# A change to a kernel

A Trainium2 kernel in Tile. Each change is traced through the code before it is run; then its result is given, and at the end why.

## The inputs

From the reference program:

~~~python
D_MODEL = 1024
BATCH = 1
SEQ = 1024
DEPTH = 1
GRID_W = 64
CTX_LEN = 256
D_MIX = D_MODEL
SSD_WIDTH = D_MIX // 2
SSD_HEADDIM = 64
SSD_HEADS = SSD_WIDTH // SSD_HEADDIM
SSD_GROUPS = 2
HEADS_PER_GROUP = SSD_HEADS // SSD_GROUPS
SSD_STATE = 128
SSD_CONV = 3
SSD_CHUNK = 128
XBC_WIDTH = SSD_WIDTH + 2 * SSD_GROUPS * SSD_STATE
FNET_WIDTH = D_MIX // 4
FNET_GROUPS = 4
FNET_GDIM = FNET_WIDTH // FNET_GROUPS
POOL_WINDOWS = (2, 4, 8, 16)
POOL_WIDTH = D_MIX // 4
POOL_GDIM = POOL_WIDTH // len(POOL_WINDOWS)
D_FF = 256 * ((8 * D_MODEL // 3 + 255) // 256)
FFN_CONV = 3
OFF_Z = 0
OFF_XBC = OFF_Z + SSD_WIDTH
OFF_DT = OFF_XBC + XBC_WIDTH
OFF_FNET = OFF_DT + 2 * SSD_HEADS
OFF_POOL = OFF_FNET + FNET_WIDTH
N_IN = OFF_POOL + POOL_WIDTH
ALPHA = (2.0 * DEPTH) ** 0.25
BETA = (8.0 * DEPTH) ** -0.25
EPS = 1e-6
kernel_name = "hybrid_ssd_fourier_pool_convffn_prefix"
~~~

The reference program's inputs, by name, type and shape:

~~~text
x: float32 [1, 1024, 1024]
c: float32 [1, 1024]
ctx: float32 [1, 256, 1024]
c_ctx: float32 [1024]
w_ada: float32 [1, 1024, 6144]
b_ada: float32 [1, 6144]
w_in: float32 [1, 1024, 2064]
ssd_conv_w: float32 [1, 3, 1024]
ssd_conv_b: float32 [1, 1024]
ssd_dt_bias: float32 [1, 2, 8]
ssd_a_log: float32 [1, 2, 8]
ssd_d: float32 [1, 8]
ssd_norm_w: float32 [1, 512]
fnet_w: float32 [1, 4, 64, 64]
pool_w: float32 [1, 4, 64, 64]
pool_scale: float32 [1, 256]
w_out: float32 [1, 1024, 1024]
ln1_g: float32 [1, 1024]
ln1_b: float32 [1, 1024]
ffn_w_up: float32 [1, 1024, 5632]
ffn_conv_w: float32 [1, 3, 3, 5632]
ffn_conv_b: float32 [1, 5632]
ffn_w_down: float32 [1, 2816, 1024]
ln2_g: float32 [1, 1024]
ln2_b: float32 [1, 1024]
~~~

## The kernel

This version passes the check below. Parts that the changes do not touch are left out, as marked.

~~~python
import math
from contextlib import ExitStack
import concourse.bass as bass
import concourse.tile as tile
from concourse import mybir
from concourse._compat import with_exitstack
F32 = mybir.dt.float32
F32R = mybir.dt.float32r
AF = mybir.ActivationFunctionType
ALU = mybir.AluOpType
PSUM = bass.MemoryType.PSUM
P = 128
D = 1024
T = 1024
NT = T // P
KD = D // P
NCTX = 256
DFF = 2816
NPAIR = DFF // P
ALPHA = 2.0 ** 0.25
EPS = 1e-6
def rev_ap(t, hi, n):
    a = t[:, hi : hi + 1]
    return bass.AP(a.tensor, a.offset, [list(a.ap[0]), [-1, n]])
# ... lines 25 to 30 left out
):
    nc = tc.nc
    V, S, G, TE = nc.vector, nc.scalar, nc.gpsimd, nc.tensor
# ... lines 34 to 36 left out
    cp = ctx.enter_context(tc.tile_pool(name="cp", bufs=1))
    hp = ctx.enter_context(tc.tile_pool(name="hp", bufs=1))
    psx = [None, None, None]
    def open_psum(na, nb):
        if psx[0] is not None:
            psx[0].close()
        psx[:] = ExitStack(), na, nb
        psx.append(psx[0].enter_context(tc.tile_pool(name=f"ps{na}", bufs=1, space=PSUM, reuse_waits="tile")))
    open_psum(3, 2)
    sm = ctx.enter_context(tc.tile_pool(name="sm", bufs=2))
    qp = ctx.enter_context(tc.tile_pool(name="qp", bufs=1))
    slx = ExitStack()
    sl = slx.enter_context(tc.tile_pool(name="sl", bufs=1))
    def psa(name):
        return psx[-1].tile([P, 1024], F32, tag="A", name=name, bufs=psx[1])
    def psb(name):
        return psx[-1].tile([P, 512], F32, tag="B", name=name, bufs=psx[2])
    def qt(tag, name, shape=(P, 1024), dt=F32):
        return qp.tile(list(shape), dt, tag=tag, name=name)
    rings = {"raw": ("wr0", "wr1"), "W": ("W0", "W1"), "EM": ("EM0", "EM1"), "wp": ("w0", "w1")}
    rings["EU"] = ("EM0", "q12", "EM1", "q13")
    turn = {}
    def ring(key, name, shape=(P, 1024), dt=F32):
        i = turn[key] = turn.get(key, -1) + 1
        return qt(rings[key][i % len(rings[key])], name, shape, dt)
    def half(tag, name, shape=(P, 512), dt=F32):
        return sl.tile(list(shape), dt, tag=tag, name=name, bufs=2)
    xr = {}
    def load_x(t):
        xr[t] = qt(f"q{t}", f"xr{t}")
        nc.sync.dma_start(xr[t], x[t * P : (t + 1) * P, :])
    load_x(0)
    mat = cp.tile([P, 4, P], F32, name="mat")
    nc.sync.dma_start(mat, k_mat)
    ident, tri_f, tri_b, ones = mat[:, 0, :], mat[:, 1, :], mat[:, 2, :], mat[:, 3, :]
# ... lines 72 to 84 left out
    tp = psb("prow_t")
    TE.transpose(tp[:, :P], prow, ident)
    col = cp.tile([P, 70], F32, name="col")
    V.tensor_copy(col, tp[:, :70])
    V.tensor_scalar(col[:, 62:70], col[:, 62:70], 1.0, None, op0=ALU.add)
    epsc = cp.tile([P, 1], F32, name="epsc")
    V.memset(epsc, EPS)
    sil = cp.tile([P, KD, 32], F32, tag="sil", name="sil")
# ... lines 93 to 95 left out
    def cw(tap, tl):
        return col[:, 16 + tap * 8 + tl : 17 + tap * 8 + tl]
    def cb(tl):
        return col[:, 40 + tl : 41 + tl]
    def htile(tag, name):
        return hp.tile([P, KD, 512], F32R, tag=tag, name=name)
    def newton(r, v, n, name):
        t = sm.tile([P, n], F32, tag=f"rt{n}", name=f"{name}_t")
        if n == 1:
            V.tensor_scalar(t, r, r, v, op0=ALU.mult, op1=ALU.mult)
            V.tensor_scalar(t, t, -0.5, 1.5, op0=ALU.mult, op1=ALU.add)
            q = sm.tile([P, n], F32, tag=f"rq{n}", name=f"{name}_q")
            V.tensor_scalar(q, t, r, None, op0=ALU.mult)
            return q
        V.tensor_tensor(t, r, r, op=ALU.mult)
        V.tensor_tensor(t, t, v, op=ALU.mult)
        V.tensor_scalar(t, t, -0.5, 1.5, op0=ALU.mult, op1=ALU.add)
        q = sm.tile([P, n], F32, tag=f"rq{n}", name=f"{name}_q")
        V.tensor_tensor(q, r, t, op=ALU.mult)
        return q
    def rstd(var, n, name, scale=1.0):
        v = sm.tile([P, n], F32, tag=f"rv{n}", name=f"{name}_v")
        V.tensor_scalar(v, var, scale, EPS, op0=ALU.mult, op1=ALU.add)
        s = sm.tile([P, n], F32, tag=f"rs{n}", name=f"{name}_s")
        S.activation(s, v, AF.Sqrt)
        r = sm.tile([P, n], F32, tag=f"rr{n}", name=f"{name}_r")
        V.reciprocal(r, s)
        return newton(r, v, n, name)
    def ln_stats(srcs, name):
        n = len(srcs)
        mv = sm.tile([P, n, 2], F32, tag=f"bmv{n}", name=f"{name}_mv")
        for i, src in enumerate(srcs):
            st = sm.tile([P, 2, 6], F32, tag="bst", name=f"{name}_st{i}")
# ... lines 129 to 132 left out
        nmr = sm.tile([P, n], F32, tag=f"nmr{n}", name=f"{name}_nmr")
# ... lines 134 to 138 left out
    def modulate(xns, c0, c1, sc, sh, hi, lo, tmps, lo_eng, name, via_act=False):
        n = len(xns)
        w, kk = n * P, 4 // n
        for k0 in range(c0, c1, kk):
            pt = psb(f"{name}_{k0}")
            for k in range(kk):
                for i, xn in enumerate(xns):
                    TE.transpose(pt[:, k * w + i * P : k * w + i * P + P], xn[:, (k0 + k) * P : (k0 + k + 1) * P], ident)
            tmp = tmps()
            a = hi(k0, k0 + kk)
            for k in range(kk):
# ... lines 150 to 152 left out
                elif not via_act:
                    S.activation(a[:, k, :], src, AF.Identity, bias=sh(k0 + k), scale=sc(k0 + k))
                    V.tensor_scalar(tmp[:, k * w : k * w + w], src, sc(k0 + k), sh(k0 + k), op0=ALU.mult, op1=ALU.add)
                else:
                    S.activation(tmp[:, k * w : k * w + w], src, AF.Identity, bias=sh(k0 + k), scale=sc(k0 + k))
            tv = tmp[:, 0:512].rearrange("p (k n) -> p k n", n=w)
            if via_act == 2 and (k0 // kk) % 2:
                S.copy(a, tv)
            elif via_act:
                V.tensor_copy(a, tv)
            lo_eng().tensor_tensor(lo(k0, k0 + kk), tv, a.bitcast(F32), op=ALU.subtract)
    def cycle(*items):
        st = [-1]
        def nxt():
            st[0] += 1
            return items[st[0] % len(items)]
        return nxt
    def split(raw, hi, lo, eng=None):
        S.activation(hi, raw, AF.Identity)
        (eng or G).tensor_tensor(lo, raw, hi.bitcast(F32), op=ALU.subtract)
    ZW = 264
    def wraw(name):
        return ring("raw", name, [P, 4, ZW])
    wtags = cycle(("wh0", "wl0"), ("wh1", "wl1"))
    def wblock(c0, name, tags=None):
        raw = wraw(f"{name}_r")
        rv = raw[:].rearrange("p a b -> p (a b)")[:, 0:1024].rearrange("p (k n) -> p k n", n=P)
        nc.sync.dma_start(rv, w_in[:, c0 : c0 + P].rearrange("(k p) n -> p k n", p=P))
        th, tl = tags or wtags()
        wh, wl = qt(th, f"{name}_h", [P, KD, P], F32R), qt(tl, f"{name}_l", [P, KD, P], F32R)
        split(rv, wh[:], wl[:], V)
        return wh, wl
    def zload(j, q):
        raw = wraw(f"zb{j}{q}_r")
        rows = w_in[q * 512 : (q + 1) * 512, :].rearrange("(k p) n -> p k n", p=P)
        if j == 0:
            nc.sync.dma_start(raw[:, :, 0:16], rows[:, :, 1536:1552])
            nc.sync.dma_start(raw[:, :, 16:ZW], rows[:, :, 0:248])
        else:
            nc.sync.dma_start(raw, rows[:, :, 248:512])
        return raw
    def zsplit(j, q, raw, tags):
        wh, wl = qt(tags[0], f"zb{j}{q}_h", [P, 4, ZW], F32R), qt(tags[1], f"zb{j}{q}_l", [P, 4, ZW], F32R)
        split(raw[:], wh[:], wl[:], G if (j, q) == (1, 1) else V)
        return wh, wl
    wa = {}
    watag = cycle(*(f"q{i}" for i in range(8, 14)))
    def load_wa(qd):
        for kk in range(KD):
            if kk % 2 == 0:
                t = qt(watag(), f"wa{qd}{kk}", [P, 2, 2, 256])
            wa[qd, kk] = t[:, kk % 2]
            src = w_ada[kk * P : (kk + 1) * P, 0:2048].rearrange("p (s n) -> p s n", s=2)
            nc.sync.dma_start(wa[qd, kk], src[:, :, qd * 256 : qd * 256 + 256])
    zb = {}
    ztags = {(0, 0): ("wh0", "wl0"), (0, 1): ("wh1", "wl1"), (1, 0): ("X0", "X1"), (1, 1): ("X2", "X3")}
    def load_z(q):
        zr = [zload(j, q) for j in range(2)]
        for j in range(2):
            zb[j, q] = zsplit(j, q, zr[j], ztags[j, q])
# ... lines 213 to 225 left out
    ada1 = sl.tile([P, 2, 8, 2], F32, name="ada1")
    def ada_quarter(qd):
# ... lines 228 to 235 left out
        for q in range(2):
            TE.transpose(pcol[:, q * 64 : q * 64 + 64], arow[0:64, q * P : q * P + P], ident[0:64, 0:64])
        f = slice(qd * 2, qd * 2 + 2)
        pcv = pcol[:, 0:128].rearrange("p (q s j) -> p s q j", s=2, j=32)
        bias = col[:, 54:70].rearrange("p (s f) -> p s f", s=2)[:, :, f]
        V.tensor_tensor(ada1[:, :, f, :], pcv[:, :, :, 0:2], bias.unsqueeze(3).broadcast_to([P, 2, 2, 2]), op=ALU.add)
    tmps = cycle(lambda: half("xw", "ht"), lambda: half("bc", "ht"))
    def latents(gi, c0, c1):
        modulate([xr[4 * gi + i] for i in range(4)], c0, c1, lambda k: ada1[:, 1, k, 0:1], lambda k: ada1[:, 0, k, 0:1],
                 lambda a, b: hh[gi][:, a:b, :], lambda a, b: hl[gi][:, a:b, :], lambda: tmps()(), cycle(V), f"h{gi}")
    def norm(dst, src, mu, r, nmr, i, eng):
        if eng is S:
            S.activation(dst, src, AF.Identity, bias=nmr[:, i : i + 1], scale=r[:, i : i + 1])
        else:
            eng.tensor_scalar(dst, src, mu[:, i : i + 1], r[:, i : i + 1], op0=ALU.subtract, op1=ALU.mult)
    st = ln_stats([xr[t] for t in range(4)], "ln1_0")
    for i in range(4):
        norm(xr[i], xr[i], *st, i, V)
    def d3(name):
        return sl.tile([P, 10, 16], F32, name=name)
    dtr = sl.tile([P, 10, 16], F32, tag="dtr", name="dtr")
    zs = nc.dram_tensor("z_scratch", [T, 512], F32, kind="Internal").ap()
    def dt_perm(ap):
        return ap.rearrange("p (d g h) -> p d g h", d=2, g=2)
    def dt_out(tl):
        return dtr[:, tl, :].rearrange("p (g d h) -> p d g h", d=2, g=2)
    def zmm(pt, j, t, k, first, last):
        wh, wl = zb[j, k // 4]
        ah = hh[t // 4][:, k, (t % 4) * P : (t % 4 + 1) * P]
        al = hl[t // 4][:, k, (t % 4) * P : (t % 4 + 1) * P]
        for i, (a, b) in enumerate(((ah, wh), (ah, wl), (al, wh))):
            TE.matmul(pt[:, j * 512 : j * 512 + ZW], a, b[:, k % 4, :], start=first and i == 0, stop=last and i == 2)
    def z_out(t, pt):
        V.tensor_copy(dt_out(t), dt_perm(pt[:, 0:16]))
        zst = ring("EM", f"zst{t}", [P, 512])
        S.activation(zst[:, 0:248], pt[:, 16:ZW], AF.Silu)
        S.activation(zst[:, 248:512], pt[:, 512 : 512 + ZW], AF.Silu)
        nc.sync.dma_start(zs[t * P : (t + 1) * P, :], zst)
    ahead = [psa(f"pz{t}") for t in range(3)]
    def z_part(qd, ts):
        for t in ts:
            for j in range(2):
                for k in range(2 * qd, 2 * qd + 2):
                    zmm(ahead[t], j, t, k, k == 0, k == KD - 1)
# ... lines 280 to 293 left out
    def z_tile(t):
        pt = psa(f"pz{t}")
        for j in range(2):
            for k in range(KD):
                zmm(pt, j, t, k, k == 0, k == KD - 1)
        z_out(t, pt)
    z_tile(3)
    latents(1, 0, 8)
    adar = nc.dram_tensor("ada_scratch", [32, P], F32, kind="Internal").ap()
# ... lines 303 to 305 left out
    def ada_piece(i):
        j, kk, q = i // 16, (i % 16) // 2, i % 2
        o = 2048 + j * 2048 + q * 1024
        if i % 16 < 2:
            aacc[j, q] = qt(f"q{6 + q}", f"aacc{j}{q}")
            G.memset(aacc[j, q], 0.0)
            nc.sync.dma_start(aacc[j, q][0:1, :], b_ada[0:1, o : o + 1024])
        t = qt(ptags[i], f"wad{i}")
        nc.sync.dma_start(t, w_ada[kk * P : (kk + 1) * P, o : o + 1024])
        av = aacc[j, q][:]
        V.scalar_tensor_tensor(av, t, sil[:, kk, 0:1], av, op0=ALU.mult, op1=ALU.add)
    def ada_rows(j):
        assert npiece[0] >= 16 * (j + 1)
        pt = psb(f"pada{j}")
        arw = half("xw", f"arw{j}")
        for b in range(4):
            TE.matmul(pt[32 * b : 32 * b + 32, :], ones[:, 0:32], aacc[j, b // 2][:, (b % 2) * 512 : (b % 2) * 512 + 512],
                      start=True, stop=True)
        S.copy(arw, pt)
        for b in range(4):
            nc.sync.dma_start(adar[j * 16 + b * 4 : j * 16 + b * 4 + 4, :].rearrange("(o a) b -> o (a b)", o=1),
                              arw[32 * b : 32 * b + 1, :])
    npiece = [0]
    def pieces(n):
        for _ in range(n):
            if npiece[0] < 32:
                ada_piece(npiece[0])
                npiece[0] += 1
# ... lines 334 to 346 left out
    def proj_feat(w, pt, mids=()):
        mids = list(mids)
        wh, wl = w
        for k in range(KD):
            for i, (a, b) in enumerate(((wh, hh), (wh, hl), (wl, hh))):
                for q in range(2):
                    TE.matmul(pt[:, q * 512 : q * 512 + 512], a[:, k, :], b[q][:, k, :],
                              start=k == 0 and i == 0, stop=k == KD - 1 and i == 2)
            if k % 2 == 1 and mids:
                for f in mids.pop(0):
                    f()
    def proj_ctx(whk, wlk, pt):
        i = 0
        for k in range(KD):
            ch_, cl_ = hch[k // 4][:, k % 4, :], hcl[k // 4][:, k % 4, :]
            for a, b in ((whk(k), ch_), (whk(k), cl_), (wlk(k), ch_)):
                TE.matmul(pt[:, 0:NCTX], a, b, start=i == 0, stop=i == 23)
                i += 1
    def dt_ctx():
        pt = psb("pdtc")
        proj_ctx(lambda k: zb[0, k // 4][0][:, k % 4, 0:P], lambda k: zb[0, k // 4][1][:, k % 4, 0:P], pt)
        dct = half("xw", "dct", [P, NCTX])
        V.tensor_copy(dct[0:16, :], pt[0:16, 0:NCTX])
        return dct
    par = sl.tile([P, 40], F32, name="par")
    nc.sync.dma_start(par[:, 0:16], ssd_dt_bias[0].rearrange("d h -> (d h)").partition_broadcast(P))
    nc.sync.dma_start(par[:, 16:32], ssd_a_log[0].rearrange("d h -> (d h)").partition_broadcast(P))
    nc.sync.dma_start(par[:, 32:40], ssd_d[0].partition_broadcast(P))
    dcol = par[:, 32:40]
    pe = sl.tile([P, 2, 17], F32, name="pe")
    nc.sync.dma_start(pe, k_pool)
    parp = sl.tile([P, 32], F32, name="parp")
    for j in range(2):
        V.tensor_copy(parp[:, 16 * j : 16 * j + 16].rearrange("p (g d h) -> p d g h", d=2, g=2),
                      dt_perm(par[:, 16 * j : 16 * j + 16]))
    def b10(ap):
        return ap.unsqueeze(1).broadcast_to([P, 10, 16])
    dtv, etot, ecs, ncs = (d3(n) for n in ("dtv", "etot", "ecs", "ncs"))
    nea = sl.tile([P, 16], F32, name="nea")
    wdec = sl.tile([P, 10, 16], F32, name="wdec")
    scr = nc.dram_tensor("cs_scratch", [P, P], F32, kind="Internal").ap()
    dts = {}
    def dsel(ap, d):
        return ap.rearrange("p (t d h) -> p t d h", d=2, h=4)[:, :, d, :]
    def dv(t, tl, d):
        return t[:, tl, :].rearrange("p (g d h) -> p g d h", g=2, d=2)[:, :, d, :]
    def decay_a(dct):
        for j in range(2):
            pt = psb(f"pdct{j}")
            TE.transpose(pt[:, 0:16], dct[0:16, j * P : (j + 1) * P], ident[0:16, 0:16])
            V.tensor_copy(dt_out(8 + j), dt_perm(pt[:, 0:16]))
        dtmp = qt("q15", "dtmp", [P, 6, 10, 16])
        dt1, dt2, dt3, dA, cs, tot = (dtmp[:, i] for i in range(6))
        V.tensor_tensor(dtr, dtr, b10(parp[:, 0:16]), op=ALU.add)
        V.tensor_scalar(dt1, dtr, -1.0, None, op0=ALU.mult)
        V.tensor_tensor(dt1, dt1, dtr, op=ALU.min)
        S.activation(dt1, dt1, AF.Exp)
        S.activation(nea, parp[:, 16:32], AF.Exp)
        V.tensor_scalar(dt2, dt1, 2.0, None, op0=ALU.add)
        V.reciprocal(dt3, dt2)
        V.tensor_tensor(dt1, dt1, dt3, op=ALU.mult)
        V.tensor_tensor(dt2, dt1, dt1, op=ALU.mult)
        V.tensor_scalar(dt3, dt2, 1.0 / 15.0, None, op0=ALU.mult)
        for m in (13, 11, 9, 7, 5, 3):
            V.scalar_tensor_tensor(dt3, dt3, 1.0 / m, dt2, op0=ALU.add, op1=ALU.mult)
        V.scalar_tensor_tensor(dt3, dt3, 1.0, dt1, op0=ALU.add, op1=ALU.mult)
        V.tensor_scalar(dtr, dtr, 0.0, None, op0=ALU.max)
        V.scalar_tensor_tensor(dtv, dt3, 2.0, dtr, op0=ALU.mult, op1=ALU.add)
        V.tensor_scalar(nea, nea, -1.0, None, op0=ALU.mult)
        V.tensor_tensor(dA, dtv, b10(nea[:]), op=ALU.mult)
        dts.update(dA=dA, cs=cs, tot=tot)
    def decay_b():
        dAf = dts["dA"].rearrange("p t n -> p (t n)")
        cs, tot = dts["cs"], dts["tot"]
        pt = psb("pcs")
        TE.matmul(pt[:, 0:160], tri_f, dAf, start=True, stop=True)
        TE.matmul(pt[:, 160:320], tri_b, dAf, start=True, stop=True)
        TE.matmul(pt[:, 320:480], ones, dAf, start=True, stop=True)
        csf = cs.rearrange("p t n -> p (t n)")
        V.tensor_copy(dsel(csf, 0), dsel(pt[:, 0:160], 0))
        V.tensor_copy(dsel(csf, 1), dsel(pt[:, 160:320], 1))
        V.tensor_copy(tot.rearrange("p t n -> p (t n)"), pt[:, 320:480])
        S.activation(etot, tot, AF.Exp)
        S.activation(ecs, cs, AF.Exp)
        V.tensor_scalar(ncs, cs, -1.0, None, op0=ALU.mult)
        V.tensor_tensor(wdec, tot, cs, op=ALU.subtract)
        S.activation(wdec, wdec, AF.Exp)
        V.tensor_tensor(wdec, wdec, dtv, op=ALU.mult)
        V.tensor_tensor(dv(wdec, 8, 0), dv(wdec, 8, 0), dv(etot, 9, 0), op=ALU.mult)
        V.tensor_tensor(dv(wdec, 9, 1), dv(wdec, 9, 1), dv(etot, 8, 1), op=ALU.mult)
    def decay_c():
        csf = dts["cs"].rearrange("p t n -> p (t n)")
        pt = psb("pcsT")
        TE.transpose(pt[:, 0:P], csf[:, 0:128], ident)
        csT = half("xw", "csT", [P, P])
        V.tensor_copy(csT, pt[:, 0:P])
        nc.sync.dma_start(scr, csT)
    blocks = [("B", 4), ("C", 6), ("B", 5), ("C", 7), ("x", 0), ("x", 1), ("x", 2), ("x", 3)]
    bT, cT, btok, xtok = [None] * 2, [None] * 2, [None] * 2, [None] * 4
    btc = sl.tile([P, 2, 256], F32, name="btc")
    xtc = [None]
    def xch(ch):
        return xtok[ch // 2][:, ch % 2, :]
    def conv1d(pt, n, tl, acc):
        S.activation(acc[:, 0:n], pt[:, 0:n], AF.Identity, bias=cb(tl), scale=cw(1, tl))
        V.scalar_tensor_tensor(acc[:, 1:n], pt[:, 0 : n - 1], cw(0, tl), acc[:, 1:n], op0=ALU.mult, op1=ALU.add)
        V.scalar_tensor_tensor(acc[:, 0 : n - 1], pt[:, 1:n], cw(2, tl), acc[:, 0 : n - 1], op0=ALU.mult, op1=ALU.add)
        S.activation(acc[:, 0:n], acc[:, 0:n], AF.Silu)
# ... lines 455 to 473 left out
    def block_b(kind, tl, dst, acc):
        if kind == "C":
            return
        tts = [psb(f"tt{tl}{h}") for h in range(2)]
        for q in range(NT):
            TE.transpose(tts[q // 4][:, (q % 4) * P : (q % 4 + 1) * P], dst[:, q * P : (q + 1) * P], ident)
        if kind == "x":
            if tl == 0:
                xtok[:] = [qt(f"X{i}", f"xt{i}", [P, 2, 512]) for i in range(4)]
                xtc[0] = qt("q14", "xtc", [P, 2, 512])
            for q in range(4):
                (V.tensor_copy if q % 2 else S.copy)(xtok[q][:, :, tl * P : (tl + 1) * P],
                                                     tts[q // 2][:, (q % 2) * 256 : (q % 2) * 256 + 256].rearrange("p (a n) -> p a n", n=P))
        else:
            btok[tl - 4] = qt(f"q{tl}", f"btok{tl}", [P, NT, P])
            for h in range(2):
                (S.copy if h else V.tensor_copy)(btok[tl - 4][:, h * 4 : h * 4 + 4, :], tts[h][:].rearrange("p (a n) -> p a n", n=P))
        tt = psb(f"ttc{tl}")
        for q in range(2):
            TE.transpose(tt[:, q * P : (q + 1) * P], acc[:, q * P : (q + 1) * P], ident)
        o = xtc[0][:, :, tl * P : (tl + 1) * P] if tl < 4 else btc[:, :, (tl - 4) * P : (tl - 3) * P]
        V.tensor_copy(o, tt[:, 0:256].rearrange("p (a n) -> p a n", n=P))
    t12 = mat[:, 1:3, :]
    ms = nc.dram_tensor("m_scratch", [NT, P, 1024], F32, kind="Internal").ap()
    def chunk_pre(ch, g):
        l = slice(ch * P, ch * P + P)
        pg = psb(f"pg{ch}{g}")
        TE.matmul(pg[:, 0:P], bT[g][:, l], cT[g][:, l], start=True, stop=True)
        eu = ring("EU", f"EU{ch}{g}", [P, 2, 4, P])
        E, U = eu[:, 0], eu[:, 1]
        gt = sl.tile([P, 2, P], F32, tag="gt", name=f"gt{ch}{g}")
        V.tensor_tensor(gt, pg[:, 0:P].unsqueeze(1).broadcast_to([P, 2, P]), t12, op=ALU.mult)
        f = g * 8
        V.tensor_tensor(U, gt[:, 0, :].unsqueeze(1).broadcast_to([P, 4, P]),
                        dtv[:, ch, f : f + 4].unsqueeze(2).broadcast_to([P, 4, P]), op=ALU.mult)
        for h in range(4):
            f, b = g * 8 + h, g * 8 + 4 + h
            if h % 2 == 0:
                bc = half("bc", f"bc{ch}{g}{h}", [P, 2, 2, P])
                r = scr[ch * 16 + f : ch * 16 + f + 1, :]
                nc.sync.dma_start(bc, bass.AP(r.tensor, r.offset, [[0, P], [4 * P, 2], [P, 2], [1, P]]))
                if g == 0:
                    G.tensor_tensor(E[:, h : h + 2, :], bc[:, 0],
                                    ncs[:, ch, f : f + 2].unsqueeze(2).broadcast_to([P, 2, P]), op=ALU.add)
                else:
                    for i in range(2):
                        S.activation(E[:, h + i, :], bc[:, 0, i, :], AF.Identity, bias=ncs[:, ch, f + i : f + i + 1])
            if g == 1:
                V.scalar_tensor_tensor(E[:, h, :], bc[:, 1, h % 2, :], ncs[:, ch, b : b + 1], E[:, h, :], op0=ALU.add,
                                       op1=ALU.min)
            else:
                S.activation(bc[:, 1, h % 2, :], bc[:, 1, h % 2, :], AF.Identity, bias=ncs[:, ch, b : b + 1])
                if h % 2:
                    V.tensor_tensor(E[:, h - 1 : h + 1, :], E[:, h - 1 : h + 1, :], bc[:, 1], op=ALU.min)
            V.scalar_tensor_tensor(U[:, h, :], gt[:, 1, :], dtv[:, ch, b : b + 1], U[:, h, :], op0=ALU.mult, op1=ALU.add)
        S.activation(E, E, AF.Exp)
        G.tensor_tensor(U, U, E, op=ALU.mult)
        nc.sync.dma_start(ms[ch][:, g * 512 : g * 512 + 512], U.rearrange("p a b -> p (a b)"))
    order = (4, 5, 6, 7, 3, 2, 1, 0)
    pres = [(ch, 0) for ch in order] + [(ch, 1) for ch in order]
    def pre(n):
        return [lambda a=pres.pop(0): chunk_pre(*a) for _ in range(min(n, len(pres)))]
    dct = [None]
    def dtc():
        dct[0] = dt_ctx()
    todo = {0: [[dtc], [], [], [lambda: decay_a(dct[0])]], 1: [[], [lambda: block_b(*prev)], [], [decay_b]],
            2: [[], [decay_c], [], []]}
    prev = None
    for bi in range(8):
        w = wnext
        if bi < 7:
            wnext = wblock(512 + blocks[bi + 1][1] * P, f"wx{blocks[bi + 1][1]}")
# ... lines 546 to 554 left out
    ss = nc.dram_tensor("s_scratch", [NT, P, 2, 512], F32, kind="Internal").ap()
    def xweight(eng, src, tl, d, name):
        xw = half("xw", name, [P, 2, 256])
        eng.tensor_tensor(xw[:].rearrange("p g (h q) -> p g h q", q=64),
                          src.rearrange("p (g h q) -> p g h q", g=2, q=64),
                          dv(wdec, tl, d).unsqueeze(3).broadcast_to([P, 2, 4, 64]), op=ALU.mult)
        return xw
    stag = [cycle("q6", "q7"), cycle("q12", "q13")]
    state = [None, None]
    def init_state(d):
        pt = psb(f"pinit{d}")
        xw = [xweight(V if j else G, xtc[0][:, j, :], 8 + j, d, f"xwc{d}{j}") for j in range(2)]
        for g in range(2):
            for j in range(2):
                TE.matmul(pt[:, g * 256 : g * 256 + 256], btc[:, j, g * P : g * P + P], xw[j][:, g, :],
                          start=j == 0, stop=j == 1)
        state[d] = qt(stag[d](), f"st{d}_0", [P, 2, 256])
        S.copy(state[d], pt[:].rearrange("p (g n) -> p g n", g=2))
        nc.sync.dma_start(ss[7 * d][:, d, :], state[d][:].rearrange("p g n -> p (g n)"))
    def state_step(n, d):
        ch = 7 - n if d else n
# ... lines 576 to 580 left out
        V.tensor_tensor(dst[:].rearrange("p g (h q) -> p g h q", q=64),
                                      src[:].rearrange("p g (h q) -> p g h q", q=64),
                                      dv(etot, ch, d).unsqueeze(3).broadcast_to([P, 2, 4, 64]), op=ALU.mult)
        V.tensor_tensor(dst, dst, pt[:].rearrange("p (g n) -> p g n", g=2), op=ALU.add)
        state[d] = dst
        nc.sync.dma_start(ss[ch + 1 - 2 * d][:, d, :], dst[:].rearrange("p g n -> p (g n)"))
    def steps(n):
        return [lambda: state_step(n, 0), lambda: state_step(n, 1)]
    PQW = [None]
    def four_weights():
        pq = qt("q15", "PQW", [P, 768])
        G.memset(pq, 0.0)
        PQ = pq[:, 0:512].rearrange("p (j q n) -> p j q n", j=2, q=2)
        pw = pq[:, 512:768].rearrange("p (j n) -> p j n", j=2)
        cf = half("bc", "cf", [P, 3, P])
        c64, fw = cf[:, 0:2, :], cf[:, 2, :].rearrange("p (j d) -> p j d", j=2)
        nc.sync.dma_start(c64, k_c64)
# ... lines 598 to 611 left out
    def four_fold(j, f, tag):
# ... lines 613 to 618 left out
        V.tensor_tensor(fe[:, 1:512], f[:, 1:512], r, op=ALU.add)
        V.tensor_tensor(fo[:, 1:512], f[:, 1:512], r, op=ALU.subtract)
        f4t = qt(tag, f"f4{j}")
        f4 = f4t[:].rearrange("p (a n) -> p a n", n=256)
        for a, src, op in ((0, fe, ALU.add), (1, fe, ALU.subtract), (2, fo, ALU.subtract), (3, fo, ALU.add)):
            V.tensor_tensor(f4[:, a, 1:256], src[:, 1:256], rev_ap(src, 511, 255), op=op)
        V.tensor_tensor(f4[:, 0, 0:1], fe[:, 0:1], fu[:, 0:1], op=ALU.add)
        V.tensor_tensor(f4[:, 1, 0:1], fe[:, 0:1], fu[:, 0:1], op=ALU.subtract)
        V.memset(f4[:, 2, 0:1], 0.0)
        V.tensor_copy(f4[:, 3, 0:1], fo[:, 256:257])
        ex = sm.tile([P, 4], F32, tag="fex", name=f"fex{j}")
        V.tensor_copy(ex[:, 0:1], fe[:, 256:257])
        V.tensor_reduce(ex[:, 2:4], f4[:, 0, :].rearrange("p (n e) -> p e n", e=2), axis=mybir.AxisListType.X, op=ALU.add)
        V.tensor_tensor(ex[:, 1:2], ex[:, 2:3], ex[:, 3:4], op=ALU.subtract)
        V.tensor_tensor(ex[:, 1:2], ex[:, 1:2], ex[:, 0:1], op=ALU.add)
        return f4t, ex
    fts = {}
    def four_chan(j, f4t, ex):
        PQ = PQW[0][0]
# ... lines 638 to 646 left out
        yx = sm.tile([P, 3], F32, tag="fyx", name=f"fyx{j}")
# ... lines 648 to 650 left out
    def four_dft(j, y):
        ft, yx = fts[j]
        py = psa(f"py{j}")
# ... lines 654 to 662 left out
        def strided(ap, first, step, n):
            a = ap[:, first : first + 1]
            return bass.AP(a.tensor, a.offset, [list(a.ap[0]), [step, n]])
        V.tensor_tensor(strided(y, 1, 2, 256), py[:, 256:512], yo[:, 256:512], op=ALU.add)
        V.tensor_tensor(strided(y, 1023, -2, 256), py[:, 256:512], yo[:, 256:512], op=ALU.subtract)
        for i in range(2):
            sc = yx[:, 0:1] if i == 0 else yx[:, 2:3]
# ... lines 670 to 673 left out
            V.scalar_tensor_tensor(strided(y, 1024 - 2 * m0, -4, n), strided(py, m0, 2, n), sc, strided(yo, m0, 2, n),
                                   op0=ALU.add, op1=ALU.subtract)
        V.tensor_copy(y[:, 512:513], yx[:, 1:2])
    W = T + 32
    def proj_p(j, w, mids):
        pt = psa(f"pp{j}")
        proj_feat(w, pt, mids)
        t = qt(f"q{8 + j}", f"pT{j}", [P, W])
        G.memset(t[:, 0:16], 0.0)
        G.memset(t[:, T + 16 : W], 0.0)
        S.copy(t[:, 16 : T + 16], pt)
        return t
    def pool_sums(j, p):
        def wt(name):
            return ring("W", f"{name}_{j}", [P, W])
# ... lines 689 to 703 left out
    def pool_res(j, p):
        for hf in range(2):
            r = slice(hf * 64, hf * 64 + 64)
            s = psums[j][hf]
            V.scalar_tensor_tensor(p[r, 24 : T + 8], s[r, 24 : T + 8], pe[r, j, 16:17], p[r, 24 : T + 8],
                                   op0=ALU.mult, op1=ALU.subtract)
            for a, b in ((16, 0), (T + 8, 8)):
                V.tensor_tensor(s[r, a : a + 8], s[r, a : a + 8], pe[r, j, b : b + 8], op=ALU.mult)
                V.tensor_tensor(p[r, a : a + 8], s[r, a : a + 8], p[r, a : a + 8], op=ALU.subtract)
    def pool_mix(j, p):
        pool_res(j, p)
        pw = PQW[0][1]
        pts = [psb(f"ppool{j}{q}") for q in range(2)]
        for q in range(2):
            TE.matmul(pts[q], pw[:, j, :], p[:, 16 + q * 512 : 528 + q * 512], start=True, stop=True)
        for q in range(2):
            S.activation(p[:, q * 512 : q * 512 + 512], pts[q], AF.Identity, scale=col[:, 52 + j : 53 + j])
    zzt = cycle(*(["bc"]))
    yT = [None] * 4
    ytag = {2: "q0", 3: "q12", 1: "q13", 0: "q7"}
    lastc = [None]
    loads = {}
    def chunk_load(ch):
        M = ring("EM", f"M{ch}", [P, 8, P])
        nc.sync.dma_start(M[:].rearrange("p a b -> p (a b)"), ms[ch])
        st = ring("S", f"S{ch}", [P, 2, 512])
        nc.sync.dma_start(st, ss[ch])
        zz = half("bc", f"z{ch}")
        nc.sync.dma_start(zz, zs[ch * P : (ch + 1) * P, :])
        loads[ch] = M, st, zz
    rings["S"] = ("q10", "q11")
    rings["t1"] = ("q4",)
    def chunk_y(ch):
        l = slice(ch * P, ch * P + P)
        xt = xch(ch)
        M, st, zz = loads[ch]
        y = half("xw", f"y{ch}")
        G.tensor_tensor(y[:].rearrange("p (h q) -> p h q", q=64), xt.rearrange("p (h q) -> p h q", q=64),
                        dcol.unsqueeze(2).broadcast_to([P, 8, 64]), op=ALU.mult)
        t1 = ring("t1", f"t1_{ch}", [P, 2, 2, 256])
        pos = []
        for g in range(2):
            po = psb(f"po{ch}{g}")
            pos.append(po)
            for d in range(2):
                TE.matmul(po[:, d * 256 : d * 256 + 256], cT[g][:, l], st[:, d, g * 256 : g * 256 + 256], start=True,
                          stop=True)
        pd = psb(f"pd{ch}")
        for i in range(8):
            TE.matmul(pd[:, i * 64 : i * 64 + 64], M[:, i, :], xt[:, i * 64 : i * 64 + 64], start=True, stop=True)
        for g in range(2):
            V.tensor_tensor(t1[:, g].rearrange("p d (h q) -> p (d h) q", q=64),
                            pos[g][:].rearrange("p (a q) -> p a q", q=64),
                            ecs[:, ch, g * 8 : g * 8 + 8].unsqueeze(2).broadcast_to([P, 8, 64]), op=ALU.mult)
        yv = y[:].rearrange("p (g n) -> p g n", g=2)
        V.tensor_tensor(y, y, pd, op=ALU.add)
        for d in range(2):
            V.tensor_tensor(yv, yv, t1[:, :, d, :], op=ALU.add)
        V.tensor_tensor(y, y, zz, op=ALU.mult)
        ssq = sm.tile([P, 2], F32, tag="ss", name=f"ss{ch}")
        for g in range(2):
            S.activation(zz[:, g * 256 : g * 256 + 256], y[:, g * 256 : g * 256 + 256], AF.Square,
                         accum_out=ssq[:, g : g + 1])
        r = sm.tile([P, 2], F32, tag="sr", name=f"sr{ch}")
        S.activation(r, ssq, AF.Ln, bias=epsc, scale=1.0 / 256.0)
        S.activation(r, r, AF.Exp, scale=-0.5)
        return ch, y, yv, ssq, r
    def chunk_norm(ch, y, yv, ssq, r):
        v = sm.tile([P, 2], F32, tag="sv", name=f"sv{ch}")
        V.tensor_scalar(v, ssq, 1.0 / 256.0, EPS, op0=ALU.mult, op1=ALU.add)
        r = newton(r, v, 2, f"ssn{ch}")
        V.tensor_tensor(yv, yv, r.unsqueeze(2).broadcast_to([P, 2, 256]), op=ALU.mult)
    def chunk_out(ch, y, *_):
        py = psb(f"pyt{ch}")
        for k in range(4):
            TE.transpose(py[:, k * P : k * P + P], y[:, k * P : k * P + P], ident)
        if yT[ch // 2] is None:
            yT[ch // 2] = qt(ytag[ch // 2], f"yT{ch // 2}", [P, 4, 256])
        for k in range(4):
            S.activation(yT[ch // 2][:, k, (ch % 2) * P : (ch % 2) * P + P], py[:, k * P : k * P + P], AF.Identity,
                         scale=col[:, 48 + k : 49 + k])
    def Y(i):
        def f():
            if i > 0:
                chunk_norm(*lastc[0])
            if i < NT:
                cur = chunk_y(order[i])
            if i > 0:
                chunk_out(*lastc[0])
            if i < NT:
                lastc[0] = cur
            if i + 2 < NT:
                chunk_load(order[i + 2])
        return f
    KO = (0, 1, 2, 3, 4, 6, 5, 7)
# ... lines 799 to 801 left out
    def wo_prep(i):
        if i == 0:
            g1b[0] = qt("q5", "g1b")
            nc.sync.dma_start(g1b[0], adar[0:8, :].rearrange("a b -> (a b)").partition_broadcast(P))
        k = KO[i]
        raw = ring("raw", f"wor{k}")
        nc.sync.dma_start(raw, w_out[k * P : (k + 1) * P, :])
        (G if i % 2 else V).tensor_tensor(raw, raw, g1b[0], op=ALU.mult)
        wo[k] = qt(wotag[i][0], f"woh{k}", dt=F32R), qt(wotag[i][1], f"wol{k}", dt=F32R)
        split(raw[:], wo[k][0][:], wo[k][1][:], V if i % 2 else G)
    yh, yl = [None, None], [None, None]
    leng = cycle(G, V)
    def yhl():
        if yh[0] is None:
            for q in range(2):
                yh[q], yl[q] = htile(f"H{q}", f"yh{q}"), htile(f"H{2 + q}", f"yl{q}")
    def y_split(*prs):
        yhl()
        for pr in prs:
            q, s = pr // 2, slice((pr % 2) * 256, (pr % 2) * 256 + 256)
            split(yT[pr][:], yh[q][:, 0:4, s], yl[q][:, 0:4, s], leng())
    def fp_split(*js):
        yhl()
        for j in js:
            yy = (f0[0], f1[0], p0, p1)[j]
            for q in (1, 0):
                split(yy[:, q * 512 : q * 512 + 512], yh[q][:, 4 + j, :], yl[q][:, 4 + j, :], leng())
    xatag = ("X0", "EM0", "q7", "q13", "q3", "q2", "q4", "q5")
    xa = [None] * NT
    def out_mm(pt, t, k, first, last):
        q = t // 4
        a = yh[q][:, k, (t % 4) * P : (t % 4 + 1) * P]
        b = yl[q][:, k, (t % 4) * P : (t % 4 + 1) * P]
        for i, (u, v) in enumerate(((a, wo[k][0]), (a, wo[k][1]), (b, wo[k][0]))):
            for nb in range(2):
                TE.matmul(pt[:, nb * 512 : nb * 512 + 512], u, v[:, nb * 512 : nb * 512 + 512],
                          start=first and i == 0, stop=last and i == 2)
    def out_tiles(ts, mids={}):
        pts = [psa(f"pout{t}") for t in ts]
        for i, k in enumerate(KO):
            for f in mids.get(i, ()):
                f()
            for t, pt in zip(ts, pts):
                out_mm(pt, t, k, i == 0, i == KD - 1)
        for t, pt in zip(ts, pts):
            xa[t] = qt(xatag[t], f"xa{t}")
            nc.sync.dma_start(xa[t], x[t * P : (t + 1) * P, :])
            V.scalar_tensor_tensor(xa[t], xa[t], ALPHA, pt, op0=ALU.mult, op1=ALU.add)
# ... lines 850 to 889 left out
    post = ctx.enter_context(tc.tile_pool(name="post", bufs=1, reuse_waits="tile"))
    lng = qt("EM1", "ln1g")
    nc.sync.dma_start(lng, ln1_g[0].partition_broadcast(P))
    lnb = post.tile([P, D], F32, tag="p1", name="ln1b")
    nc.sync.dma_start(lnb, ln1_b[0].partition_broadcast(P))
    a2r = post.tile([16, P], F32, tag="p2", name="a2r")
    nc.sync.dma_start(a2r, adar[8:24, :])
    xnc = cycle(lambda n: qt("q10", n), lambda n: qt("q11", n), lambda n: post.tile([P, D], F32, tag="p0", name=n))
    def post1(t):
        st = ln_stats([xa[t]], f"pn1_{t}")
        V.scalar_tensor_tensor(xa[t], xa[t], st[0], lng, op0=ALU.subtract, op1=ALU.mult)
        V.scalar_tensor_tensor(xa[t], xa[t], st[1], lnb, op0=ALU.mult, op1=ALU.add)
        st = ln_stats([xa[t]], f"ln2_{t}")
        xn = xnc()(f"xn{t}")
        norm(xn, xa[t], *st, 0, V if t < 2 else S)
        return xn
    h2h, h2l = [None, None], [None, None]
    rings["ht2"] = ("wr0", "wr1")
    httmp = cycle(lambda: qt("X1", "h2t", [P, 512]), lambda: post.tile([P, 512], F32, tag="p3", name="h2t"))
    ht4 = cycle(*[lambda g=g: qt(g, "h2t", [P, 512]) for g in ("wr0", "wr1", "X1")], lambda: post.tile([P, 512], F32, tag="p3", name="h2t"))
    def post2(ts, xns):
        q = ts[0] // 4
        if h2h[q] is None:
            h2h[q], h2l[q] = htile(f"H{q}", f"h2h{q}"), htile(f"H{2 + q}", f"h2l{q}")
        o = (min(ts) % 4) * P
        xs = [xn for _, xn in sorted(zip(ts, xns), key=lambda a: a[0])]
        modulate(xs, 0, 8, lambda k: ada2[:, 8 + k : 9 + k], lambda k: ada2[:, k : k + 1],
                 lambda a, b: h2h[q][:, a:b, o : o + 2 * P], lambda a, b: h2l[q][:, a:b, o : o + 2 * P],
                 lambda: (ht4 if ts[0] > 4 else httmp)()(),
                 cycle(G) if ts[0] > 1 else cycle(G, V), f"h2_{ts[0]}", 2 if ts[0] == 1 else 1)
    n76 = post1(7), post1(6)
    pt = psb("pa2")
    TE.transpose(pt[:, 0:16], a2r, ident[0:16, 0:16])
    ada2 = cp.tile([P, 16], F32, name="ada2")
    V.tensor_copy(ada2[:, 0:8], pt[:, 0:8])
# ... lines 925 to 935 left out
    NCT = 2 * NPAIR
    chan = [(n // 2) + (n % 2) * NPAIR for n in range(NCT)]
    utags = cycle(("wh0", "wl0"), ("wh1", "wl1"))
    def up_weights(n):
        ct = chan[n]
        raw = ring("ht2", f"wur{ct}", [P, KD, P])
        nc.sync.dma_start(raw, w_up[:, ct * P : (ct + 1) * P].rearrange("(k p) n -> p k n", p=P))
        th, tl = utags()
        wh, wl = qt(th, f"wuh{ct}", [P, KD, P], F32R), qt(tl, f"wul{ct}", [P, KD, P], F32R)
        split(raw[:], wh[:], wl[:])
        return wh, wl
    cvtag = cycle("p0", "p1", "p2")
    def cvt(name, shape=(P, T)):
        return post.tile(list(shape), F32, tag=cvtag(), name=name)
    ffc = cp.tile([P, 440], F32, tag="sil", name="ffc")
    ffr = post.tile([110, 4, P], F32, tag="p2", name="ffr")
# ... lines 952 to 976 left out
    def conv2d(pt, ct, rows, acc=None):
        before = lastv[0] if acc is None else None
# ... lines 979 to 982 left out
        for a, b in rows:
            S.activation(acc[:, a * 64 : b * 64], pt[:, a * 64 : b * 64], AF.Identity, bias=ffc[:, 396 + ct : 397 + ct],
                         scale=ffc[:, 176 + ct : 177 + ct])
            for i, (dy, dx) in enumerate(taps):
                w = (dy + 1) * 3 + dx + 1
                r0, r1 = max(a, -dy), min(b, 16 - max(0, dy))
                c0, c1 = max(0, -dx), 64 - max(0, dx)
                dst = av[:, r0:r1, c0:c1]
                with tc.issue_after(before.ins) if before and i == 0 else ExitStack():
# ... lines 992 to 996 left out
    def up_half(pt, w, q):
        for k in range(KD):
            for j, (a, b) in enumerate(((w[0], h2h), (w[0], h2l), (w[1], h2h))):
                TE.matmul(pt[:, q * 512 : q * 512 + 512], a[:, k, :], b[q][:, k, :],
                          start=k == 0 and j == 0, stop=k == KD - 1 and j == 2)
# ... lines 1002 to 1011 left out
    for j in range(4):
        TE.transpose(pt[:, j * 110 : j * 110 + 110], ffr[:, j, :], ident[0:110, 0:110])
    V.tensor_copy(ffc, pt[:, 0:440])
    for n in range(3):
# ... lines 1016 to 1020 left out
    g2b = post.tile([P, D], F32, tag="p3", name="g2b")
# ... lines 1022 to 1024 left out
    for n in range(NCT):
# ... lines 1026 to 1051 left out
        tg = gtags[i % 4]
        gh, gl = qt(tg[0], f"gh{i}", dt=F32R), qt(tg[1], f"gl{i}", dt=F32R)
        for h in range(parts):
            s = slice(h * T // parts, (h + 1) * T // parts)
# ... lines 1056 to 1060 left out
        G.tensor_tensor(raw, raw, g2b, op=ALU.mult)
# ... lines 1062 to 1072 left out
    NG = len(group)
    accs = {}
    def last_mm(t, a, b):
        for nb in range(2):
            s = slice(nb * 512, nb * 512 + 512)
            for m in range(a, b):
                _, gh, gl, wh, wl = group[m]
                u, v = gh[:, t * P : (t + 1) * P], gl[:, t * P : (t + 1) * P]
                for i, (u_, v_) in enumerate(((u, wh), (u, wl), (v, wh))):
                    TE.matmul(accs[t][nb], u_, v_[:, s], start=m == 0 and i == 0, stop=m == NG - 1 and i == 2)
    def last_acc(t, one):
        if one:
            pt = psa(f"pl{t}")
            accs[t] = pt[:, 0:512], pt[:, 512:1024], pt
        else:
            accs[t] = psb(f"pl{t}0"), psb(f"pl{t}1"), None
    NPOOL = 5
    def post_last(t):
# ... lines 1091 to 1099 left out
        if late or t == NPOOL - 1:
            mv = sm.tile([P, 2], F32, tag="bmv1", name=f"pn2_{t}_mv")
            st = sm.tile([P, 2, 6], F32, tag="bst", name=f"pn2_{t}_st")
# ... lines 1103 to 1107 left out
        else:
            sc = cvt(f"lnsc{t}")
            acc2 = sm.tile([P, 2], F32, tag="lnacc", name=f"lnacc{t}")
            S.activation(sc, z, AF.Identity, accum_out=acc2[:, 0:1])
            nmu = sm.tile([P, 1], F32, tag="nmu", name=f"nmu{t}")
# ... lines 1113 to 1115 left out
        if not late:
            nmr = sm.tile([P, 1], F32, tag="nmr1", name=f"nmr{t}")
# ... lines 1118 to 1150 left out
    mat = np.zeros((P, 4, P), np.float32)
# ... lines 1152 to 1178 left out
_INS = ["x", "c", "ctx", "c_ctx", "w_ada", "b_ada", "w_in", "ssd_conv_w", "ssd_conv_b", "ssd_dt_bias", "ssd_a_log",
        "ssd_d", "ssd_norm_w", "fnet_w", "pool_w", "pool_scale", "w_out", "ln1_g", "ln1_b", "ffn_w_up", "ffn_conv_w",
        "ffn_conv_b", "ffn_w_down", "ln2_g", "ln2_b"]
_CONSTS = ["k_mat", "k_dft", "k_c64", "k_pool"]
_OUTS = [((1, T, D), "float32")]
def kernel(**inputs):
# ... lines 1185 to 1192 left out
    for name in _INS + _CONSTS:
        a = _np.ascontiguousarray(cst[name] if name in cst else inputs[name])
        arrays[f"in_{name}_dram"] = a
        args.append(nc.dram_tensor(f"in_{name}_dram", a.shape, _mybir.dt.from_np(a.dtype), kind="ExternalInput").ap())
    for i, (shape, dtype) in enumerate(_OUTS):
        dt = _mybir.dt.from_np(_np.dtype(dtype))
        args.append(nc.dram_tensor(f"out_{i}_dram", shape, dt, kind="ExternalOutput").ap())
# ... lines 1200 to 1205 left out
~~~

## The check

Each version is built for the chip and then run in the instruction-level simulator with its race detector on. The run must end, and the outputs must be finite and agree with the reference within bounds. A version can fail by a data race, a semaphore race, a deadlock, NaN or inf, wrong values, a read of memory that it has not written, or a refusal by the build. The simulator fills memory that was never written with NaN and refuses most reads of bytes that still belong to an earlier tile. Tile gives a tile its slot at its first write; tiles of one tag take their slots in the order in which the code first writes them, while other ready work may be reordered; a deadlock over slots is found when the kernel is built.

## Change 1, to the kernel above

~~~diff
--- before.py
+++ after.py
@@ -381,7 +381,7 @@
                       dt_perm(par[:, 16 * j : 16 * j + 16]))
     def b10(ap):
         return ap.unsqueeze(1).broadcast_to([P, 10, 16])
-    dtv, etot, ecs, ncs = (d3(n) for n in ("dtv", "etot", "ecs", "ncs"))
+    dtv, etot, ecs, ncs, ldt = (d3(n) for n in ("dtv", "etot", "ecs", "ncs", "ldt"))
     nea = sl.tile([P, 16], F32, name="nea")
     wdec = sl.tile([P, 10, 16], F32, name="wdec")
     scr = nc.dram_tensor("cs_scratch", [P, P], F32, kind="Internal").ap()
@@ -414,6 +414,11 @@
         V.scalar_tensor_tensor(dtv, dt3, 2.0, dtr, op0=ALU.mult, op1=ALU.add)
         V.tensor_scalar(nea, nea, -1.0, None, op0=ALU.mult)
         V.tensor_tensor(dA, dtv, b10(nea[:]), op=ALU.mult)
+        V.tensor_scalar(dt2, dtv, 1e-36, None, op0=ALU.max)
+        S.activation(dt1, dt2, AF.Ln)
+        S.activation(dt3, dt1, AF.Exp, scale=-1.0)
+        V.tensor_tensor(dt3, dt3, dt2, op=ALU.mult)
+        V.scalar_tensor_tensor(ldt, dt3, -1.0, dt1, op0=ALU.add, op1=ALU.add)
         dts.update(dA=dA, cs=cs, tot=tot)
     def decay_b():
         dAf = dts["dA"].rearrange("p t n -> p (t n)")
@@ -428,7 +433,7 @@
         V.tensor_copy(tot.rearrange("p t n -> p (t n)"), pt[:, 320:480])
         S.activation(etot, tot, AF.Exp)
         S.activation(ecs, cs, AF.Exp)
-        V.tensor_scalar(ncs, cs, -1.0, None, op0=ALU.mult)
+        V.tensor_tensor(ncs, ldt, cs, op=ALU.subtract)
         V.tensor_tensor(wdec, tot, cs, op=ALU.subtract)
         S.activation(wdec, wdec, AF.Exp)
         V.tensor_tensor(wdec, wdec, dtv, op=ALU.mult)
@@ -493,41 +498,37 @@
             TE.transpose(tt[:, q * P : (q + 1) * P], acc[:, q * P : (q + 1) * P], ident)
         o = xtc[0][:, :, tl * P : (tl + 1) * P] if tl < 4 else btc[:, :, (tl - 4) * P : (tl - 3) * P]
         V.tensor_copy(o, tt[:, 0:256].rearrange("p (a n) -> p a n", n=P))
-    t12 = mat[:, 1:3, :]
     ms = nc.dram_tensor("m_scratch", [NT, P, 1024], F32, kind="Internal").ap()
+    later = mybir.dt.uint32
+    skip = sl.tile([P, NT, 8], F32, name="skip")
+    below = sl.tile([P, P], F32, name="below")
+    V.tensor_tensor(below, mat[:, 3, :], tri_f, op=ALU.subtract)
+    junk = sl.tile([P, P], F32, name="junk")
     def chunk_pre(ch, g):
         l = slice(ch * P, ch * P + P)
         pg = psb(f"pg{ch}{g}")
         TE.matmul(pg[:, 0:P], bT[g][:, l], cT[g][:, l], start=True, stop=True)
+        gt = sl.tile([P, P], F32, tag="gt", name=f"gt{ch}{g}", bufs=2)
+        V.tensor_copy(gt, pg[:, 0:P])
+        gd = sm.tile([P, 1], F32, tag="gd", name=f"gd{ch}{g}")
+        V.scalar_tensor_tensor(junk, pg[:, 0:P], 1.0, ident, op0=ALU.mult, op1=ALU.mult, accum_out=gd)
+        f = g * 8
+        V.scalar_tensor_tensor(skip[:, ch, g * 4 : g * 4 + 4], dtv[:, ch, f + 4 : f + 8], gd, dcol[:, g * 4 : g * 4 + 4],
+                               op0=ALU.mult, op1=ALU.add)
         eu = ring("EU", f"EU{ch}{g}", [P, 2, 4, P])
         E, U = eu[:, 0], eu[:, 1]
-        gt = sl.tile([P, 2, P], F32, tag="gt", name=f"gt{ch}{g}")
-        V.tensor_tensor(gt, pg[:, 0:P].unsqueeze(1).broadcast_to([P, 2, P]), t12, op=ALU.mult)
-        f = g * 8
-        V.tensor_tensor(U, gt[:, 0, :].unsqueeze(1).broadcast_to([P, 4, P]),
-                        dtv[:, ch, f : f + 4].unsqueeze(2).broadcast_to([P, 4, P]), op=ALU.mult)
         for h in range(4):
             f, b = g * 8 + h, g * 8 + 4 + h
             if h % 2 == 0:
                 bc = half("bc", f"bc{ch}{g}{h}", [P, 2, 2, P])
                 r = scr[ch * 16 + f : ch * 16 + f + 1, :]
                 nc.sync.dma_start(bc, bass.AP(r.tensor, r.offset, [[0, P], [4 * P, 2], [P, 2], [1, P]]))
-                if g == 0:
-                    G.tensor_tensor(E[:, h : h + 2, :], bc[:, 0],
-                                    ncs[:, ch, f : f + 2].unsqueeze(2).broadcast_to([P, 2, P]), op=ALU.add)
-                else:
-                    for i in range(2):
-                        S.activation(E[:, h + i, :], bc[:, 0, i, :], AF.Identity, bias=ncs[:, ch, f + i : f + i + 1])
-            if g == 1:
-                V.scalar_tensor_tensor(E[:, h, :], bc[:, 1, h % 2, :], ncs[:, ch, b : b + 1], E[:, h, :], op0=ALU.add,
-                                       op1=ALU.min)
-            else:
-                S.activation(bc[:, 1, h % 2, :], bc[:, 1, h % 2, :], AF.Identity, bias=ncs[:, ch, b : b + 1])
-                if h % 2:
-                    V.tensor_tensor(E[:, h - 1 : h + 1, :], E[:, h - 1 : h + 1, :], bc[:, 1], op=ALU.min)
-            V.scalar_tensor_tensor(U[:, h, :], gt[:, 1, :], dtv[:, ch, b : b + 1], U[:, h, :], op0=ALU.mult, op1=ALU.add)
+                G.tensor_tensor(bc[:, 1], bc[:, 1], ncs[:, ch, b : b + 2].unsqueeze(2).broadcast_to([P, 2, P]), op=ALU.add)
+            S.activation(E[:, h, :], bc[:, 0, h % 2, :], AF.Identity, bias=ncs[:, ch, f : f + 1])
+            if h % 2:
+                V.copy_predicated(E[:, h - 1 : h + 1, :], below.bitcast(later).unsqueeze(1).broadcast_to([P, 2, P]), bc[:, 1])
         S.activation(E, E, AF.Exp)
-        G.tensor_tensor(U, U, E, op=ALU.mult)
+        V.tensor_tensor(U, E, gt.unsqueeze(1).broadcast_to([P, 4, P]), op=ALU.mult)
         nc.sync.dma_start(ms[ch][:, g * 512 : g * 512 + 512], U.rearrange("p a b -> p (a b)"))
     order = (4, 5, 6, 7, 3, 2, 1, 0)
     pres = [(ch, 0) for ch in order] + [(ch, 1) for ch in order]
@@ -739,7 +740,7 @@
         M, st, zz = loads[ch]
         y = half("xw", f"y{ch}")
         G.tensor_tensor(y[:].rearrange("p (h q) -> p h q", q=64), xt.rearrange("p (h q) -> p h q", q=64),
-                        dcol.unsqueeze(2).broadcast_to([P, 8, 64]), op=ALU.mult)
+                        skip[:, ch, :].unsqueeze(2).broadcast_to([P, 8, 64]), op=ALU.mult)
         t1 = ring("t1", f"t1_{ch}", [P, 2, 2, 256])
         pos = []
         for g in range(2):
~~~

### Trace

1. Hunks in order.
- H1: `ldt` joins the `d3` tiles, [P,10,16] fp32 in `sl`.
- H2: `decay_a` gains five instructions on `dt1`, `dt2`, `dt3` (slices of `dtmp`, tag q15) and `ldt`; one Ln, one Exp.
- H3: `ncs` becomes `ldt - cs`.
- H4: `t12` goes; new `sl` tiles `skip` [P,8,8], `below` [P,P], `junk` [P,P]; `gt` becomes [P,P] with `bufs=2`; `gd` [P,1] in `sm`; `pg` (tag B) is read twice by VectorE; `bc[:, 1]` is updated in place by GpSimd; `E` is written by ScalarE and `copy_predicated`; `U = E * gt`.
- H5: `chunk_y` reads `skip[:, ch, :]` in place of `dcol`.

2. H2, values. `dt2 = max(dtv, 1e-36)` is positive. `dt1 = Ln(dt2)`, `dt3 = Exp(-dt1) * dt2`, `ldt = (dt3 - 1) + dt1`: one Newton step for ln(dt). At the clamp, dt1 is about -82.9 and exp(82.9) is 1e36, below the fp32 maximum 3.4e38. `dt1`, `dt2`, `dt3` are slices 0 to 2; their last old reader is `V.scalar_tensor_tensor(dtv, dt3, 2.0, dtr, ...)`, which precedes the new writes. `dA`, `cs`, `tot` are slices 3 to 5 and are untouched.

3. H3. Is `ldt` written before its read? `todo` puts `decay_a` at block 0 and `decay_b` at block 1, and all 160 columns are written. The only printed reader of `ncs` is `chunk_pre`; `wdec` uses `tot`, `cs`, `dtv` directly and keeps its value.

4. Who writes the inputs of `below`? `mat` comes from the DMA of `k_mat` at the start; `mat[:, 3, :]` is `ones`. `TE.matmul(pt[:, 0:160], tri_f, dAf)` gives cs[m] = sum over k of tri_f[k,m] dA[k], a forward cumulative sum, so tri_f[k,m] is 1 for k <= m and `below`[p,n] is 1.0 for p > n. As uint32 that is 0x3F800000 or 0. The lines of `_consts` that fill `mat` are left out; the diagonal being inside `tri_f` follows from the inclusive sum that the old product used.

5. Index run of `bc`. Pattern `[[0,P],[4*P,2],[P,2],[1,P]]` from row ch*16+f: bc[p,d,i,n] is row ch*16+f+4d+i of `scr`.
- ch=4, g=0, h=0: f=0, b=4, rows 64,65 and 68,69; GpSimd adds `ncs[:,4,4:6]`; ScalarE writes E[:,0] with `ncs[:,4,0]`.
- h=1: f=1, E[:,1] from bc[:,0,1] (row 65); the predicated copy fills E[:,0:2] from bc[:,1].
- h=2: f=2, b=6, rows 66,67 and 70,71, `ncs[:,4,6:8]`.
- ch=7, g=1, h=2: f=10, b=14, rows 122,123,126,127, `ncs[:,7,14:16]`; inside 128 rows and 16 columns.
- ch=0, g=1, h=3: f=11, bc[:,0,1] is row 11. Heads match throughout.

6. Can the Exp overflow now that `min` is gone? For n >= p, E = cs_f[n] - cs_f[p] + ln dt_f[p], with cs_f[n] - cs_f[p] <= 0 since dA < 0. For n < p the forward value can be positive, but `copy_predicated` replaces it with cs_b[n] - cs_b[p] + ln dt_b[p], again at most ln dt. `S.activation(E, E, AF.Exp)` comes after both predicated copies and reads what they wrote. The result is bounded by dt.

7. Does the value agree? Old: U = G[p,n] (tri_f dt_f[p] + tri_b dt_b[p]) exp(min), which on the diagonal is G[p,p] (dt_f + dt_b). New M holds G dt_f exp(..) for n >= p and G dt_b exp(..) for n < p; the missing term is G[p,p] dt_b[p] x[p]. `gd` is the row sum of pg times `ident`, that is G[p,p], provided the accumulator adds. `skip = dtv[:, ch, f+4:f+8] * gd + dcol[:, g*4:g*4+4]`; layout (g d h) puts d=1 at g*8+4 to g*8+8, and head g*4+h matches column g*4+h of `skip` and of `dcol`. `chunk_y` multiplies xt by it per token and head. The sum is equal. The rounding of ln dt added to cs is of the size already present in cs.

8. Is `skip` fully written before `chunk_y`? `pres` holds all 16 pairs (ch, g), each writing four of eight columns. `chunk_load` reads the whole of `ms[ch]`, both halves, which the same `chunk_pre` calls write, and `chunk_y` uses `loads[ch]`. So both writes of `skip[:, ch]` are traced earlier. `dcol` comes from the DMA into `par[:, 32:40]`, traced above `chunk_pre`.

9. Slots. `gt` with two slots is first written by `V.tensor_copy(gt, ...)` and released by the last VectorE product of the same call; that product needs E, hence `bc` and an EU slot. `bc` of call n waits for `bc` of call n-1, released by its predicated copy on VectorE, which needs neither `gt` nor `pg` of call n. The EU slot is now first written by ScalarE after `bc` lands, rather than by VectorE; its earlier owner is released by a DMA to `ms` or `zs`, independent of this call. `pg` is released earlier than `gt`. `gd` has two slots with a one-instruction life. No cycle appears.

10. Engines and banks. Both readers of `pg` are VectorE, so the bank sees one reader after the matmul; the `junk` instruction has one PSUM tensor input. In the changed instructions GpSimd touches `bc`, `ncs`, `skip`, `xt` and `y`, all SBUF. GpSimd writes bc[:,1] while ScalarE reads bc[:,0]: disjoint bytes. `junk` is rewritten every call by VectorE, a write-after-write that Tile tracks. The kernel has no manual semaphores, so no wait leaves with the removed block.

11. Space. Added per partition: `ldt` 640, `skip` 256, `below` 512, `junk` 512; `gt` stays 1024 (1 x 1024 to 2 x 512); `gd` about 64 with padding. About 1984 bytes. The total cannot be formed, since some allocations are left out; the many reused tags suggest a tight fit.

12. Legality of the two new forms. The Trainium skill, "VectorE: DVE Perf Modes", names CopyPredicated among the instructions whose SBUF inputs must share a start partition; all three operands start at partition 0. The operand shapes agree at [P,2,P], the mask with a zero step in the middle dimension. Whether a uint32 mask is accepted with fp32 data, or a broadcast mask beside contiguous data, the Trainium skill does not say. The same page describes an op that writes out its accumulator as a main instruction plus an accumulator read; `gd` is fp32. Whether `scalar_tensor_tensor` with `op1=ALU.mult` accumulates by addition, the Trainium skill does not say; a different reduction would make `gd` wrong. These stay open.

13. Weighing. Indices, ordering, slots and algebra close in steps 2 to 10. No printed line shows a certain fault. The remaining risks, in the order they would be met: a refusal over space or over the predicated copy's operands (H), then a wrong `gd` (F). The riskiest new access is the Exp over E, closed by `V.copy_predicated(E[:, h - 1 : h + 1, :], below..., bc[:, 1])` covering every p > n first. The forecast is a pass, with moderate confidence.

Verdict before the run: it passes the check (chance of passing: 62 in 100).

### Result

The version passed the check. It also gave the right result on a Trainium2 chip.

## Why change 1 passed

A near version produced NaN or inf:

~~~text
NonfiniteError: dt.float32@bc400_1551_set+384:[[512, 128], [1, 128]]_acted has 24 nonfinite elements, 0.146484375%
~~~

From that version to this one:

~~~diff
--- before.py
+++ after.py
@@ -524,7 +524,9 @@
                 r = scr[ch * 16 + f : ch * 16 + f + 1, :]
                 nc.sync.dma_start(bc, bass.AP(r.tensor, r.offset, [[0, P], [4 * P, 2], [P, 2], [1, P]]))
-            S.activation(E[:, h, :], bc[:, 0, h % 2, :], AF.Exp, bias=ncs[:, ch, f : f + 1])
-            S.activation(U[:, h, :], bc[:, 1, h % 2, :], AF.Exp, bias=ncs[:, ch, b : b + 1])
-        V.copy_predicated(E, below.bitcast(later).unsqueeze(1).broadcast_to([P, 4, P]), U)
+                G.tensor_tensor(bc[:, 1], bc[:, 1], ncs[:, ch, b : b + 2].unsqueeze(2).broadcast_to([P, 2, P]), op=ALU.add)
+            S.activation(E[:, h, :], bc[:, 0, h % 2, :], AF.Identity, bias=ncs[:, ch, f : f + 1])
+            if h % 2:
+                V.copy_predicated(E[:, h - 1 : h + 1, :], below.bitcast(later).unsqueeze(1).broadcast_to([P, 2, P]), bc[:, 1])
+        S.activation(E, E, AF.Exp)
         V.tensor_tensor(U, E, gt.unsqueeze(1).broadcast_to([P, 4, P]), op=ALU.mult)
         nc.sync.dma_start(ms[ch][:, g * 512 : g * 512 + 512], U.rearrange("p a b -> p (a b)"))
~~~

The easiest break is the Exp in `chunk_pre`. The change removes the `min` that kept the exponent non-positive. For n < p the forward exponent cs_f[n] - cs_f[p] + ln dt_f[p] grows with the distance, and the backward one does so for n > p; fp32 exp overflows above about 88.7. The rule comes from the code: select, then exponentiate. `V.copy_predicated(E[:, h - 1 : h + 1, :], below..., bc[:, 1])` replaces the forward exponent wherever p > n, and `S.activation(E, E, AF.Exp)` follows, so every exponent is at most ln dt.

The near version ran `S.activation(E[:, h, :], bc[:, 0, h % 2, :], AF.Exp, ...)` and its twin into `U` over the full square and selected afterwards. The message names an activation on `bc400`, offset 384, 128 x 128: chunk 4, g=0, h=0. In the [P,2,2,P] tile, 384 = 256 + 128 is bc[:,1,1,:], read at h=1 by the Exp into `U`; 24 of 16384 elements (0.146%) are non-finite. They likely lie at n > p, which the predicated copy never takes, so the simulator stopped on an intermediate; that version on a chip is not run.

The trace in hindsight. Step 6 decided it: it asked whether the Exp overflows without `min` and closed on the predicated copy preceding the Exp, the order that the near version reverses. One clause of step 9 is false: the earlier owner of an EU slot is not always released by a DMA to `ms` or `zs`, since `rings["EU"]` also holds q12 and q13, tags that `watag` gives to `wa` tiles before; its conclusion stands, as the build found no deadlock. Steps 4, 8 and 11 rested on left-out lines: the fill of `mat`, the calls of `pre` and `Y`, the space total. Step 7 rested on the accumulator adding. The pass and the right result on the chip settle the doubts of steps 11 and 12: the space fits, the uint32 broadcast mask is accepted with fp32 data, and `gd` comes out as the diagonal of `pg`.

To carry over. When a change removes a clamp such as `min` before an Exp over a triangular decay matrix, work out the sign of the exponent in each triangle and check that the mask is applied before the Exp, not after it.
